# A change to a kernel

A Trainium2 kernel in raw Bass. Each change is traced through the code before it is run; then its result is given, and at the end why.

## The inputs

From the reference program:

~~~python
D_MODEL = 1024
BATCH = 1
SEQ = 1024
DEPTH = 2
CHUNK = 64
N_A_LAYERS = DEPTH // 2
N_B_LAYERS = DEPTH - N_A_LAYERS
GMLP_BLOCK = 128
GMLP_FFN = 4 * D_MODEL
GMLP_HALF = GMLP_FFN // 2
GMLP_GROUPS = 8
GMLP_GROUP_DIM = GMLP_HALF // GMLP_GROUPS
HEAD_DIM = 64
N_Q_HEADS = D_MODEL // HEAD_DIM
N_KV_HEADS = max(N_Q_HEADS // 8, 1)
Q_PER_KV = N_Q_HEADS // N_KV_HEADS
WINDOW = 128
WINDOW_CHUNKS = WINDOW // CHUNK
ROPE_THETA = 10000.0
D_FF = -(-8 * D_MODEL // (3 * 256)) * 256
EPS = 1e-6
MASK_VALUE = -1e30
kernel_name = "yoco_gmlp_swa_sink_hybrid"
_drawn_inputs = setup_inputs
def setup_inputs(seed: int = 0) -> dict:
    key = jax.random.key(seed)
    ks = jax.random.split(key, 24)
    f32 = jnp.float32
    nrm = lambda k, shape, sc: jax.random.normal(k, shape, f32) * sc
    gain = lambda k, shape: 1.0 + 0.02 * jax.random.normal(k, shape, f32)
    return {
        "x": jax.random.normal(ks[0], (BATCH, SEQ, D_MODEL), f32),
        "norm_mix_pre": gain(ks[1], (DEPTH, D_MODEL)),
        "norm_mix_post": gain(ks[2], (DEPTH, D_MODEL)),
        "norm_ffn_pre": gain(ks[3], (DEPTH, D_MODEL)),
        "norm_ffn_post": gain(ks[4], (DEPTH, D_MODEL)),
        "a_w_in": nrm(ks[5], (N_A_LAYERS, D_MODEL, GMLP_FFN), D_MODEL ** -0.5),
        "a_b_in": nrm(ks[6], (N_A_LAYERS, GMLP_FFN), 0.02),
        "a_ln_g": gain(ks[7], (N_A_LAYERS, GMLP_HALF)),
        "a_ln_b": nrm(ks[8], (N_A_LAYERS, GMLP_HALF), 0.02),
        "a_w_s": nrm(ks[9], (N_A_LAYERS, GMLP_GROUPS, GMLP_BLOCK, GMLP_BLOCK), GMLP_BLOCK ** -0.5),
        "a_b_s": gain(ks[10], (N_A_LAYERS, GMLP_GROUPS, GMLP_BLOCK)),
        "a_w_out": nrm(ks[11], (N_A_LAYERS, GMLP_HALF, D_MODEL), GMLP_HALF ** -0.5),
        "kv_norm": gain(ks[12], (D_MODEL,)),
        "w_kv": nrm(ks[13], (D_MODEL, 2 * N_KV_HEADS * HEAD_DIM), D_MODEL ** -0.5),
        "b_w_q": nrm(ks[14], (N_B_LAYERS, D_MODEL, N_Q_HEADS * HEAD_DIM), D_MODEL ** -0.5),
        "b_sinks": nrm(ks[15], (N_B_LAYERS, N_Q_HEADS), 1.0),
        "b_w_o": nrm(ks[16], (N_B_LAYERS, N_Q_HEADS * HEAD_DIM, D_MODEL), (N_Q_HEADS * HEAD_DIM) ** -0.5),
        "f_w_gate_up": nrm(ks[17], (DEPTH, D_MODEL, 2 * D_FF), D_MODEL ** -0.5),
        "f_w_down": nrm(ks[18], (DEPTH, D_FF, D_MODEL), D_FF ** -0.5),
    }
def setup_inputs(seed=0):
    import zlib
    import numpy as np
    out = dict(_drawn_inputs(seed))
    spreads = {}
    factors = {'norm_ffn_post': 3.617,
     'a_ln_g': 13.704,
     'a_ln_b': 13.962,
     'a_b_s': 12.205,
     'kv_norm': 18.281,
     'b_sinks': 64.0}
    for name, (base, spread) in spreads.items():
        noise = np.random.default_rng([zlib.crc32(name.encode()), seed]).standard_normal(out[name].shape)
        drawn = base * np.exp(spread * noise) if base else spread * noise
        out[name] = __import__('jax').numpy.asarray(drawn.astype(out[name].dtype))
    for name, factor in factors.items():
        out[name] = (out[name] * factor).astype(out[name].dtype)
    return out
~~~

## The kernel

This version passes the check below. Parts that the changes do not touch are left out, as marked.

~~~python
import numpy as np
import concourse.bass as bass
from concourse import mybir
from concourse.alu_op_type import AluOpType as ALU
F32 = mybir.dt.float32
F32R = mybir.dt.float32r
ACT = mybir.ActivationFunctionType
AX_X = mybir.AxisListType.X
ds = bass.ds
P = 128
D = 1024
S = 1024
KT = D // P
TT = S // P
HALF = 512
GMLP_FFN = 4 * D
GMLP_HALF = GMLP_FFN // 2
GROUPS = 8
PAIR = 2 * P
assert GMLP_HALF // GROUPS == PAIR
D_FF = -(-8 * D // (3 * 256)) * 256
HEAD = 64
CHUNK = 64
NCHUNK = S // CHUNK
SCALE = 1.0 / float(np.sqrt(HEAD))
EPS = 1e-6
GMLP_CHUNKS = GMLP_HALF // PAIR
FFN_CHUNKS = D_FF // PAIR
V_TILES = GMLP_HALF // P
Q_PAIRS = D // PAIR
G, U, W2 = 0, 1, 2
# ... lines 32 to 40 left out
DOWN_FFN0 = 2 * GMLP_CHUNKS
DOWN_O = DOWN_FFN0 + 2 * FFN_CHUNKS
DOWN_FFN1 = DOWN_O + 2 * Q_PAIRS
DOWN_END = DOWN_FFN1 + 2 * FFN_CHUNKS
# ... lines 45 to 51 stand in the diff
USE_FFN1 = (USE_O[0], USE_O[1] + Q_PAIRS // 2, USE_O[2] + Q_PAIRS // 2)
PROJ_V = 0
PROJ_KV = PROJ_V + 2 * V_TILES
PROJ_Q = PROJ_KV + 4
PROJ_END = PROJ_Q + 2 * (D // P)
TR_COLS = 1
TR_NORM = lambda n: TR_COLS + 2 * TT * n + (2 if n else 0)
TR_WS = TR_COLS + 2 * TT
O_ORDER = ((0, 0), (0, 1), (1, 0), (1, 1), (2, 0), (3, 0), (2, 1), (3, 1))
NKV = 2
NPAIR = 4
def wait_apart(eng, sem, value):
    eng.wait_ge(sem, value)
    eng.nop(nofuse=True)
def build_trunk(nc, x, norm_mix_pre, norm_mix_post, norm_ffn_pre, norm_ffn_post, a_w_in, a_b_in, a_ln_g,
                a_ln_b, a_w_s, a_b_s, a_w_out, kv_norm, w_kv, b_w_q, b_sinks, b_w_o, f_w_gate_up,
                f_w_down, rope_cos, rope_sin, out):
    KB = 1024
    place = {"at": -(-nc.sbuf_base // 64) * 64}
    def sb(name, shape, dtype=F32, at=None):
        size = int(np.prod(shape[1:])) * 4
        if at is None:
            at = place["at"]
            place["at"] = -(-(at + size) // 64) * 64
        t = nc.alloc_sbuf_tensor_at(name, list(shape), dtype, offset=at)
        return t
    here = lambda: place["at"]
    acc = sb("acc", [P, TT, D])
    XH = sb("XH", [P, KT, S], F32R)
# ... lines 81 to 86 stand in the diff
    raw = [sb(f"raw{s}", [P, 8 * PAIR]) for s in range(3)]
    at_hid = here()
    hidH = sb("hidH", [P, 2, HALF], F32R)
# ... lines 90 to 106 stand in the diff
    sink = sb("sink", [P, NKV, NPAIR])
    vmean = sb("vmean", [P, TT, 2])
# ... lines 109 to 114 left out
    neg_sink = sb("neg_sink", [P, NKV, NPAIR])
    a_neg = sb("a_neg", [P, NKV, NPAIR])
    a_off = sb("a_off", [P, NKV, NPAIR])
    a_snk = sb("a_snk", [P, NKV, NPAIR])
# ... lines 119 to 136 stand in the diff
    x_in = x.rearrange("a (m p) d -> (a m) p d", p=P)
    out_t = out.rearrange("a (m p) d -> (a m) p d", p=P)
# ... lines 139 to 141 left out
    sem = nc.alloc_semaphore
    loaded = [sem(f"loaded{s}") for s in range(3)]
    normed_v = sem("normed_v")
    w_ready = [sem(f"w_ready{s}") for s in range(3)]
    pool_step = sem("pool_step")
    proj_full = sem("proj_full")
    act_full = sem("act_full")
    act_ready = sem("act_ready")
    mul_full = sem("mul_full")
# ... lines 151 to 153 left out
    down_full = sem("down_full")
    down_added = sem("down_added")
    acc_zero = sem("acc_zero")
    tr_full = sem("tr_full")
    tr_hi = sem("tr_hi")
    tr_free = sem("tr_free")
# ... lines 160 to 173 left out
    ws_masked = sem("ws_masked")
    sink_loaded = sem("sink_loaded")
# ... lines 176 to 185 stand in the diff
    v_parked = sem("v_parked")
    v_stat = sem("v_stat")
    v_root = sem("v_root")
    ln_step = sem("ln_step")
    bias_done = sem("bias_done")
# ... lines 191 to 204 stand in the diff
    def f(ap):
        return ap.bitcast(F32)
    def in_tile(t, b):
        v = t[:, :].rearrange("p (k f) -> p k f", k=KT)
        return lambda k: v[:, k, b * P:(b + 1) * P]
    with nc.Block() as block:
        @block.sync
        def _(sp):
            def load_in(s, use, src, first=False):
                if not first:
                    sp.wait_ge(w_ready[s], use)
                sp.dma_start(raw[s][:, :].rearrange("p (k f) -> p k f", k=KT),
                             src.rearrange("(k p) f -> p k f", p=P)).then_inc(loaded[s], 16)
# ... lines 218 to 227 left out
            def norm_tile(n, m, par, more):
                if n:
                    sp.wait_ge(h_new, TT * (n - 1) + m + 1)
                    sp.dma_start(h_to[n][ds(m, 1)].rearrange("a p d -> (a p) d"), hout[:, par, :]).then_inc(h_stored[par], 16)
                else:
                    sp.wait_ge(rt_ready, m + 1)
                if more:
                    sp.dma_start(hin[:, par, :], h_from[n][ds(m + 2, 1)].rearrange("a p d -> (a p) d")).then_inc(h_loaded[par], 16)
            def norm(n, between=lambda: None):
# ... lines 237 to 242 left out
                for m in (TT - 2, TT - 1):
                    norm_tile(n, m, m % 2, False)
            def ffn(layer):
                use = (USE_FFN0, USE_FFN1)[layer]
                gu, down = f_w_gate_up[layer], f_w_down[layer]
                def chunk(c):
                    load_in(G, use[G] + c, gu[:, ds(c * PAIR, PAIR)])
                    load_in(U, use[U] + c, gu[:, ds(c * PAIR + D_FF, PAIR)])
                    load_down(use[W2] + c, down[ds(c * PAIR, PAIR), :])
                return chunk
            rows = sg[:, 0, 0:P]
            srcs = [norm_mix_pre[0], norm_mix_pre[1], norm_ffn_pre[0], norm_ffn_pre[1], kv_norm, a_b_in[0]]
            at = 0
            for src in srcs:
                r = src.rearrange("(k p) -> k p", p=P)
                sp.dma_start(rows[at:at + r.shape[0], :], r).then_inc(consts, 16)
# ... lines 259 to 286 left out
            def load_v(g):
                sp.dma_start(raw[U][:, :], v_dram[ds(g, 1)].rearrange("a p n -> (a p) n")).then_inc(loaded[U], 16)
                for e, src in enumerate((a_ln_g, a_ln_b)):
                    sp.dma_start(lngb[:, e, :], src[0:1, ds(g * PAIR, PAIR)].to_broadcast([P, PAIR])).then_inc(loaded[U], 16)
            sp.wait_ge(v_parked, 16 * GMLP_CHUNKS)
# ... lines 292 to 298 stand in the diff
            chunk(0)
            sp.wait_ge(prod_ready, 2 * 2 * GMLP_CHUNKS)
            norm_loads(1)
            norm(1)
            with sp.Fori(1, FFN_CHUNKS) as c:
                chunk(c)
            def load_q(s, use, j):
                sp.wait_ge(w_ready[s], use)
                for b in range(2):
                    for g in range(NKV):
                        dst = raw[s][:, :].rearrange("p (k b g f) -> p k b g f", k=KT, b=2, g=NKV)[:, :, b, g, :]
                        at = (g * 8 + j * 2 + b) * HEAD
                        src = b_w_q[0][:, at:at + HEAD].rearrange("(k p) f -> p k f", p=P)
# ... lines 312 to 325 left out
            def load_o(j):
                s = (W2, U)[j % 2]
                if j:
                    sp.wait_ge(w_ready[s], USE_O[s] + j // 2)
                else:
                    sp.wait_ge(q_done, 2 + 2 * (D // P))
                for g in range(NKV):
                    dst = raw[s][g * HEAD:(g + 1) * HEAD, :].rearrange("p (t n) -> p t n", t=2)
                    lo = g * 512 + j * 2 * HEAD
                    src = b_w_o[0][lo:lo + 2 * HEAD, :].rearrange("(t p) n -> p t n", p=HEAD)
# ... lines 336 to 346 stand in the diff
                chunk(c)
            for par in range(2):
                sp.wait_ge(h_stored[par], 16 * (TT // 2) * 3)
            norm_loads(4)
            norm(4)
            for par in range(2):
                sp.wait_ge(h_stored[par], 16 * (TT // 2) * 4)
        @block.gpsimd
        def _(pool):
            total = {"gain": 0, "split": 0}
            def body(i, rounds, uses):
                gains, done = KT * sum(u[3] is not None for u in uses), 0
                for n, (s, use, data, gain, free) in enumerate(uses):
                    pool.wait_ge(*data)
                    if gain is not None:
                        pool.nop(nofuse=True)
                        for k in range(KT):
                            r = raw[s][:, k * PAIR:(k + 1) * PAIR]
                            nc.gpsimd.tensor_scalar(r, r, cols[:, gain + k:gain + k + 1], 0.0, ALU.mult, ALU.add).then_inc(gain_step, 1)
                        done += KT
                        pool.wait_ge(gain_step, i * gains + (total["gain"] + done))
                    if free is not None:
                        pool.wait_ge(*free)
                    pool.nop(nofuse=True)
                    nc.gpsimd.tensor_scalar(WH[s][:, :], raw[s][:, :], 1.0, 0.0, ALU.mult, ALU.add).then_inc(split_step, 1)
                    pool.wait_ge(split_step, i * len(uses) + (total["split"] + n + 1))
                    nc.gpsimd.tensor_tensor(WL[s][:, :], raw[s][:, :], f(WH[s][:, :]), ALU.subtract).then_inc(w_ready[s], 1)
                total["gain"] += gains * rounds
                total["split"] += len(uses) * rounds
# ... lines 376 to 379 left out
            def zero_acc(n):
                for m in range(TT):
                    pool.wait_ge(tr_full, TR_NORM(n) + 2 * m + 2)
                    nc.gpsimd.memset(acc[:, m, :], 0.0).then_inc(acc_zero, 1)
            pool.wait_ge(tr_free, 1)
            gm = GAIN_MIX[0]
            body(0, 1, [(s, 0, (loaded[s], 16), gm, None) for s in (G, W2)])
            zero_acc(0)
            with pool.Fori(0, V_TILES // 4 - 1) as i:
                body(i, V_TILES // 4 - 1, [(s, i + 1, (loaded[s], i * 16 + 32), gm, (proj_full, i * 8 + v))
# ... lines 390 to 400 stand in the diff
            loads_q = (loads_kv[0] + 1, loads_kv[1], loads_kv[2])
            loads_o = (loads_q[0] + 2 * Q_PAIRS, loads_q[1] + 2 * Q_PAIRS, loads_q[2])
            loads_ffn1 = (loads_o[0], loads_o[1] + Q_PAIRS, loads_o[2] + Q_PAIRS)
            def ffn(layer, n, before):
                use, loads = ((USE_FFN0, loads_ffn0), (USE_FFN1, loads_ffn1))[layer]
# ... lines 406 to 414 left out
            ffn(0, 1, ((act_full, 2 * STAGE_FFN[0]), (mul_full, 2 * STAGE_FFN[0]), (down_full, DOWN_BANKS * DOWN_FFN0)))
            end_ffn0 = 2 * STAGE_FFN[1]
            body(0, 1, [(G, USE_KV[G], (loaded[G], 16 * (loads_kv[G] + 1)), GAIN_KV, (act_full, end_ffn0))])
            for j in range(Q_PAIRS):
# ... lines 419 to 463 stand in the diff
        def _(pe):
            def pair3(dst, wh, wl, xh, xl, first, last):
                nc.tensor.matmul(dst, wh, xh, start=first, stop=False)
                nc.tensor.matmul(dst, wh, xl, start=False, stop=False)
                return nc.tensor.matmul(dst, wl, xh, start=False, stop=last)
            def project(dst, s, tile, b, half):
                wh, wl = tile(WH[s], b), tile(WL[s], b)
                for k in range(KT):
                    t = slice(half * HALF, (half + 1) * HALF)
                    mm = pair3(dst, wh(k), wl(k), XH[:, k, t], XL[:, k, t], k == 0, k == KT - 1)
                return mm
            def down(n, half_of_x=None, x_pair=None, s=W2, between=lambda: None):
                for m in range(4):
                    for o in range(2):
# ... lines 478 to 480 left out
                        dst = bank[4 + q % 2][:, :]
                        for t in range(2):
                            if x_pair is None:
                                lh, ll = hidH[:, t, m * P:(m + 1) * P], hidL[:, t, m * P:(m + 1) * P]
                            else:
                                tok = slice(half_of_x * HALF + m * P, half_of_x * HALF + (m + 1) * P)
# ... lines 487 to 490 left out
                            mm = nc.tensor.matmul(dst, ll, WH[s][:, c], start=False, stop=(t == 1))
# ... lines 492 to 494 left out
            def transposes(src, dst):
                for q in range(4):
                    mm = nc.tensor.transpose(dst[:, q * P:(q + 1) * P], src[:, q * P:(q + 1) * P], ident[:, :])
                return mm
            def norm_tile(n, m):
                pe.wait_ge(rt_ready, m + (TT * n + 1))
                for q in range(2):
                    before = m * 2 + TR_NORM(n) + q - 1
                    pe.wait_ge(tr_free, max(before, TR_COLS))
                    transposes(acc[:, m, q * HALF:(q + 1) * HALF], bank[6 + q]).then_inc(tr_full, 1)
            def x_ready(n, half):
                pe.wait_ge(tr_free, TR_NORM(n) + TT * (half + 1))
            def stage_ins(stage, half, s, full, first_bank, after=lambda b: None):
                free = act_ready if first_bank == 0 else prod_ready
                for b in range(2):
                    if not (isinstance(stage, int) and stage == 0):
                        pe.wait_ge(free, stage * 2 + (b - 1))
                    project(bank[first_bank + b][:, :], s, in_tile, b, half).then_inc(full, 1)
                    after(b)
            def hidden_ready(stage):
# ... lines 515 to 531 stand in the diff
                base, dbase = STAGE_FFN[layer], (DOWN_FFN0, DOWN_FFN1)[layer]
                n = 2 * layer + 1
                for h in range(2):
                    st = c * 2 + (base + h)
                    with_norm = first and h == 0
                    if h == 0:
                        pe.wait_ge(w_ready[G], c + (use[G] + 1))
# ... lines 539 to 546 left out
            def down_step(stage, n, use, c, h):
                hidden_ready(stage)
                if h == 1:
                    pe.wait_ge(w_ready[W2], c + (use[W2] + 1))
                down(n)
            def gmlp_chunk(g, first):
                for h in range(2):
                    st = g * 2 + h
                    if h == 0:
                        pe.wait_ge(w_ready[G], g + (USE_GMLP[G] + 1))
                    stage_ins(st, h, G, act_full, 0)
# ... lines 558 to 564 stand in the diff
            nc.tensor.transpose(bank[6][:, 0:NCOLS], sg[0:NCOLS, 0, 0:P], ident[0:NCOLS, 0:NCOLS]).then_inc(tr_full, 1)
            for m in range(TT // 2):
                norm_tile(0, m)
# ... lines 568 to 613 left out
            def last_down(stage, n, norm):
# ... lines 615 to 618 left out
                if norm < 4:
                    for m in range(2 if norm == 2 else 0, TT // 2):
                        norm_tile(norm, m)
                    x_ready(norm, 0)
            last_down(STAGE_FFN[0] - 1, DOWN_FFN0 - 1, 1)
# ... lines 624 to 687 stand in the diff
                    if not known or n < NCHUNK:
                        scores(n, par, kv)
                    if not known or n >= 2:
# ... lines 691 to 715 left out
        def _(act):
# ... lines 717 to 751 left out
            def last_steps(n):
                if n:
                    act.wait_ge(down_added, DOWN_BANKS * DOWN_BEFORE_NORM[n])
# ... lines 755 to 757 left out
                if n < 4:
                    norm_step(n, TT, 0, False, True, True)
# ... lines 760 to 769 stand in the diff
                if not (first and q < 2):
                    act.wait_ge(vtr_full, idx - 1)
                act.nop(nofuse=True)
                nc.scalar.activation(sg[:, q % 2, :], bank[q % 4][:, :], ACT.Gelu_apprx_tanh,
                                     bias=cols[:, ds(i * 4 + (BIAS_IN + V_TILES + 2 * (q // 4) + q % 2), 1)]).then_inc(v_act, 1)
# ... lines 775 to 795 left out
            def gmlp(g, first):
                for h in range(2):
                    stage(g * 2 + h, ACT.Gelu_apprx_tanh, lambda b: cols[:, ds(g * 2 + (BIAS_IN + b), 1)], first and h == 0)
# ... lines 799 to 816 left out
            def plain_and_rotated(r, full, src):
                e = r % 2
                act.wait_ge(proj_full, full)
                if r >= 2:
                    act.wait_ge(q_done, r - 1)
                nc.scalar.activation(qplain[e], src[:, :], ACT.Copy)
                for q in range(4):
                    a, b = q * 32, (q ^ 1) * 32
                    op = nc.scalar.activation(qrot[e][a:a + 32, :], src[b:b + 32, :], ACT.Copy)
# ... lines 826 to 839 stand in the diff
                first = isinstance(n, int) and n == 0
                act.wait_ge(s_max, u * 3 + 3)
                if not first:
                    act.wait_ge(p_full, u - 1)
                lo = CHUNK if first else 0
                nc.scalar.activation(a_snk[:, kv, :], a_off[:, kv, :], ACT.Exp)
                for j in range(NPAIR):
# ... lines 847 to 858 stand in the diff
                r = slice(kv * HEAD, (kv + 1) * HEAD)
                nc.scalar.activation(XH[r, :, ds(n * CHUNK, CHUNK)],
                                     bank[2 + kv][r, :].rearrange("p (t c) -> p t c", t=KT), ACT.Copy).then_inc(o_hi, 1)
            def attend(n):
# ... lines 863 to 875 stand in the diff
                attend(n)
            attend(NCHUNK)
            attend(NCHUNK + 1)
            act.wait_ge(down_added, DOWN_BANKS * (DOWN_BEFORE_NORM[3] - 2))
# ... lines 880 to 883 left out
        def _(dve):
# ... lines 885 to 895 left out
            def norm_step(n, k, par, has1, has2, has3, down=None):
# ... lines 897 to 910 left out
                if two:
                    src = (hout if post else hin)[:, 1 - par, :]
# ... lines 913 to 915 left out
                if one:
# ... lines 917 to 919 left out
                    nc.vector.scalar_tensor_tensor(out=a, in0=a, scalar=rstd[:, 0:1], in1=gpost[:, :],
                                                   op0=ALU.mult, op1=ALU.mult).then_inc(scaled, 1)
                    piece(2)
                    dve.wait_ge(h_loaded[par], H_LOADS[n] + (k - par) * 8 + 16)
                    if n > 1 or not isinstance(k, int) or k > 1:
                        dve.wait_ge(h_stored[par], (k - par) * 8 + 16 * (TT // 2) * (n - 1))
                    dve.wait_ge(scaled, k + (TT * (n - 1) + 1))
                    nc.vector.tensor_tensor(hout[:, par, :], hin[:, par, :], a, ALU.add).then_inc(h_new, 1)
                    piece(3)
# ... lines 929 to 935 stand in the diff
            def first_step(n, k, down=None):
                norm_step(n, k, k % 2, True, k > 0, k > 1, down)
# ... lines 938 to 944 left out
            dve.wait_ge(tr_full, 1)
            nc.vector.tensor_copy(cols[:, :], bank[6][:, 0:NCOLS]).then_inc(tr_free, 1)
            for k in range(4):
                first_step(0, k)
            last_steps(0)
# ... lines 950 to 958 stand in the diff
                dve.wait_ge(vtr_full, idx + 1)
                h, b = (q // 2) % 2, q % 2
                if q % 4 == 0 and not (first and q == 0):
                    dve.wait_ge(v_parked, i * 32 + 4 * q)
                src = bank[6 + q % 2][:, :].rearrange("p (m d) -> p m d", m=4)
# ... lines 964 to 980 left out
            def layer_norm(g):
                dve.wait_ge(loaded[U], g * 48 + 48)
                for m in range(TT):
                    op = nc.vector.tensor_scalar(vg[:, m, :], vg[:, m, :], vmean[:, m, 0:1], vrstd[:, m:m + 1],
                                                 ALU.subtract, ALU.mult)
                op.then_inc(ln_step, 1)
                dve.wait_ge(ln_step, g * 2 + 1)
# ... lines 988 to 994 stand in the diff
            def gmlp(g, first):
                for h in range(2):
                    st = g * 2 + h
                    if not (first and h == 0):
                        add_down(g * 2 + (h - 1), half=1 - h)
                    for b in range(2):
                        dve.wait_ge(mul_full, st * 2 + (b + 1))
                        mixed = bank[2 + b][:, :].rearrange("p (m i) -> p m i", m=4)
                        nc.vector.tensor_tensor(mixed, mixed, bs[:, ds(g, 1), :].to_broadcast([P, 4, P]), ALU.add).then_inc(bias_done, 1)
                        dve.wait_ge(bias_done, st * 2 + (b + 1))
                        dve.wait_ge(act_ready, st * 2 + (b + 1))
                        nc.vector.tensor_tensor(sg[:, b, :], bank[2 + b][:, :], sg[:, b, :], ALU.mult).then_inc(prod_ready, 1)
                    for b in range(2):
                        hidden_lo(st, b)
# ... lines 1009 to 1018 left out
            def ffn(layer, zeroed):
# ... lines 1020 to 1039 left out
                chunk(FFN_CHUNKS - 1, False, last=True)
                for k in (2, 3):
# ... lines 1042 to 1060 stand in the diff
                dve.wait_ge(s_full, u + 1)
                sc = bank[kv][:, :].rearrange("p (j m) -> p j m", j=NPAIR)[:, :, lo:P]
                nc.vector.reduce_max(a_max[:, kv, :], sc, AX_X).then_inc(s_max, 1)
                dve.wait_ge(s_max, u * 3 + 1)
                nc.vector.scalar_tensor_tensor(out=a_neg[:, kv, :], in0=a_max[:, kv, :], scalar=-SCALE, in1=neg_sink[:, kv, :],
                                               op0=ALU.mult, op1=ALU.min).then_inc(s_max, 1)
                dve.wait_ge(s_max, u * 3 + 2)
                nc.vector.tensor_tensor(a_off[:, kv, :], sink[:, kv, :], a_neg[:, kv, :], ALU.add).then_inc(s_max, 1)
            def normalise(n, kv):
                u = n * NKV + kv
                dve.wait_ge(s_exp, u + 1)
                nc.vector.tensor_tensor(a_den[:, kv, :], a_sum[:, kv, :], a_snk[:, kv, :], ALU.add).then_inc(s_norm, 1)
                dve.wait_ge(s_norm, u * 3 + 1)
# ... lines 1074 to 1083 stand in the diff
                nc.vector.tensor_tensor(XL[r, :, ds(n * CHUNK, CHUNK)], bank[2 + kv][r, :].rearrange("p (t c) -> p t c", t=KT),
                                        f(XH[r, :, ds(n * CHUNK, CHUNK)]), ALU.subtract).then_inc(o_lo, 1)
            def attend(n):
                known = isinstance(n, int)
                for kv in range(NKV):
                    if not known or n < NCHUNK:
                        maxima(n, kv)
# ... lines 1091 to 1098 stand in the diff
            nc.vector.tensor_scalar(neg_sink[:, :, :], sink[:, :, :], -1.0, None, ALU.mult)
            for kv in range(NKV):
                nc.vector.memset(prob[kv][:, :, 0:CHUNK], 0.0)
# ... lines 1102 to 1118 left out
def rope_tables():
    pos = np.arange(S, dtype=np.float32)
    inv = (np.float32(1.0) / (np.float32(10000.0) ** (np.arange(0, HEAD, 2, dtype=np.float32) / np.float32(HEAD)))).astype(np.float32)
# ... lines 1122 to 1140 left out
~~~

## The check

Each version is built for the chip and then run in the instruction-level simulator with its race detector on. The run must end, and the outputs must be finite and agree with the reference within bounds. A version can fail by a data race, a semaphore race, a deadlock, NaN or inf, wrong values, a read of memory that it has not written, or a refusal by the build. The simulator fills memory that was never written with NaN and refuses most reads of bytes that still belong to an earlier tile.

## Change 1, to the kernel above

~~~diff
--- before.py
+++ after.py
@@ -45,7 +45,7 @@
 DOWN_BANKS = 8
 USE_V = (0, None, 0)
 USE_GMLP = (V_TILES // 4, 0, V_TILES // 4)
-USE_FFN0 = (USE_GMLP[0] + GMLP_CHUNKS, GMLP_CHUNKS, USE_GMLP[2] + GMLP_CHUNKS)
+USE_FFN0 = (USE_GMLP[0] + GMLP_CHUNKS, 0, USE_GMLP[2] + GMLP_CHUNKS)
 USE_KV = tuple(u + FFN_CHUNKS for u in USE_FFN0)
 USE_Q = (USE_KV[0] + 1, USE_KV[1], USE_KV[2])
 USE_O = (USE_Q[0] + Q_PAIRS // 2, USE_Q[1] + Q_PAIRS // 2, USE_Q[2])
@@ -81,6 +81,11 @@
     XL = sb("XL", [P, KT, S], F32R)
     at_w = here()
     WH = [sb(f"WH{s}", [P, 8 * PAIR], F32R) for s in range(3)]
+    prob = [sb(f"prob{k}", [P, NPAIR, P], at=at_w + 2 * KB * k) for k in range(NKV)]
+    pT = [sb(f"pT{k}", [P, HALF], at=at_w + 4 * KB + 2 * KB * k) for k in range(NKV)]
+    qc = [sb(f"qc{e}", [P, KT * CHUNK], at=at_w + 24 * KB + 2 * KB * e) for e in range(2)]
+    vc = [sb(f"vc{e}", [P, P], at=at_w + 28 * KB + KB * e) for e in range(2)]
+    vn = sb("vn", [P, TT, PAIR], at=at_w + 8 * KB)
     cosT = sb("cosT", [P, S], at=at_w + 16 * KB)
     sinT = sb("sinT", [P, S], at=at_w + 20 * KB)
     WL = [sb(f"WL{s}", [P, 8 * PAIR], F32R) for s in range(3)]
@@ -90,17 +95,17 @@
     hidL = sb("hidL", [P, 2, HALF], F32R)
     stats = sb("stats", [P, TT, V_TILES, 6], at=at_hid)
     vshift = sb("vshift", [P, TT, P], at=at_hid)
+    kz1 = sb("kz1", [P, S], at=at_hid + 4 * KB)
     sg = sb("sg", [P, 2, HALF])
     junk = sb("junk", [P, D])
     gpost = sb("gpost", [P, D])
     at_e = here()
     hin = sb("hin", [P, 2, D])
     hout = sb("hout", [P, 2, D])
-    wsH = sb("wsH", [P, GROUPS, P], F32R, at=at_e)
-    wsL = sb("wsL", [P, GROUPS, P], F32R, at=at_e + 4 * KB)
+    wsT = sb("wsT", [P, GROUPS, P], at=at_e)
     bs = sb("bs", [P, GROUPS, P], at=at_e + 8 * KB)
     lngb = sb("lngb", [P, 2, PAIR], at=at_e + 12 * KB)
-    kT = sb("kT", [P, S], at=at_e)
+    kz = [sb("kz0", [P, S], at=at_e), kz1]
     vt = sb("vt", [P, TT, P], at=at_e + 4 * KB)
     ident = sb("ident", [P, P])
     cols = sb("cols", [P, NCOLS])
@@ -119,18 +124,9 @@
     a_sum = sb("a_sum", [P, NKV, NPAIR])
     a_den = sb("a_den", [P, NKV, NPAIR])
     a_inv = sb("a_inv", [P, NKV, NPAIR])
-    qcH = [WH[1][:, e * 1024:e * 1024 + 512].rearrange("p (t c) -> p t c", t=KT) for e in range(2)]
-    qcL = [WL[1][:, e * 1024:e * 1024 + 512].rearrange("p (t c) -> p t c", t=KT) for e in range(2)]
-    kcH = [WH[1][:, e * 1024 + 512:e * 1024 + 640] for e in range(2)]
-    kcL = [WL[1][:, e * 1024 + 512:e * 1024 + 640] for e in range(2)]
-    vcH = [WH[1][:, e * 1024 + 640:e * 1024 + 768] for e in range(2)]
-    vcL = [WL[1][:, e * 1024 + 640:e * 1024 + 768] for e in range(2)]
-    pTH = [WH[0][:, k * HALF:(k + 1) * HALF] for k in range(NKV)]
-    pTL = [WL[0][:, k * HALF:(k + 1) * HALF] for k in range(NKV)]
-    prob = [raw[0][:, k * HALF:(k + 1) * HALF].rearrange("p (j m) -> p j m", j=NPAIR) for k in range(NKV)]
     qplain = [raw[2][:, e * 1024:e * 1024 + 512] for e in range(2)]
     qrot = [raw[2][:, e * 1024 + 512:(e + 1) * 1024] for e in range(2)]
-    qT = acc
+    qT = acc[:, :, :].rearrange("p m n -> p (m n)")
     bank = [nc.alloc_psum_tensor(f"bank{b}", [P, HALF], F32) for b in range(8)]
     h_dram = [nc.dram_tensor(f"h{n}", [TT, P, D], F32, kind="Internal").ap() for n in range(1, 4)]
     v_dram = nc.dram_tensor("v_park", [GMLP_CHUNKS, P, TT * PAIR], F32, kind="Internal").ap()
@@ -176,10 +172,6 @@
     bs_loaded = sem("bs_loaded")
     gain_step = sem("gain_step")
     split_step = sem("split_step")
-    q_prep_hi = sem("q_prep_hi")
-    q_prep = sem("q_prep")
-    v_prep_hi = sem("v_prep_hi")
-    v_prep = sem("v_prep")
     v_act = sem("v_act")
     vtr_full = sem("vtr_full")
     vtr_free = sem("vtr_free")
@@ -191,14 +183,16 @@
     q_copied = sem("q_copied")
     rope_step = sem("rope_step")
     q_done = sem("q_done")
+    vT_copied = sem("vT_copied")
     v_copied = sem("v_copied")
+    q_staged = sem("q_staged")
+    v_staged = sem("v_staged")
     s_full = sem("s_full")
     s_max = sem("s_max")
     s_exp = sem("s_exp")
     s_norm = sem("s_norm")
     p_full = sem("p_full")
-    p_hi = sem("p_hi")
-    p_lo = sem("p_lo")
+    p_copied = sem("p_copied")
     o_full = sem("o_full")
     o_hi = sem("o_hi")
     o_lo = sem("o_lo")
@@ -292,7 +286,7 @@
             load_v(0)
             with sp.Fori(1, GMLP_CHUNKS) as g:
                 load_in(G, g + USE_GMLP[G], w_in[:, ds(g * PAIR, PAIR)])
-                sp.wait_ge(w_ready[U], g)
+                sp.wait_ge(normed_v, g)
                 load_v(g)
                 load_down(g + USE_GMLP[W2], a_w_out[0, ds(g * PAIR, PAIR), :])
             chunk = ffn(0)
@@ -336,11 +330,9 @@
                     sp.dma_start(dst, src).then_inc(loaded[s], 16)
             for j in range(Q_PAIRS):
                 load_o(j)
-            sp.wait_ge(v_prep, NCHUNK)
+            sp.wait_ge(o_full, NKV * NCHUNK)
             norm_loads(3)
             chunk = ffn(1)
-            sp.wait_ge(s_norm, 3 * NKV * NCHUNK)
-            sp.wait_ge(p_full, NKV * NCHUNK)
             chunk(0)
             norm(3)
             with sp.Fori(1, FFN_CHUNKS) as c:
@@ -390,11 +382,10 @@
                                            for s, v in ((G, 4), (W2, 8))])
             def gmlp(g, frees):
                 return [(G, g + USE_GMLP[G], (loaded[G], (g + USE_GMLP[G]) * 16 + 16), gm, frees[0]),
-                        (U, g, (normed_v, g + 1), None, frees[1]),
-                        (W2, g + USE_GMLP[W2], (loaded[W2], (g + USE_GMLP[W2]) * 16 + 16), None, frees[2])]
-            body(0, 1, gmlp(0, ((proj_full, 2 * V_TILES - 4), None, (proj_full, 2 * V_TILES))))
+                        (W2, g + USE_GMLP[W2], (loaded[W2], (g + USE_GMLP[W2]) * 16 + 16), None, frees[1])]
+            body(0, 1, gmlp(0, ((proj_full, 2 * V_TILES - 4), (proj_full, 2 * V_TILES))))
             with pool.Fori(0, GMLP_CHUNKS - 1) as i:
-                body(i, GMLP_CHUNKS - 1, gmlp(i + 1, ((act_full, i * 4 + 4), (mul_full, i * 4 + 4),
+                body(i, GMLP_CHUNKS - 1, gmlp(i + 1, ((act_full, i * 4 + 4),
                                                       (down_full, i * 2 * DOWN_BANKS + 2 * DOWN_BANKS))))
             loads_ffn0 = (USE_FFN0[G], 3 * GMLP_CHUNKS, USE_FFN0[W2])
             loads_kv = tuple(n + FFN_CHUNKS for n in loads_ffn0)
@@ -419,45 +410,35 @@
                 s = (U, G)[j % 2]
                 free = (mul_full, end_ffn0) if j == 0 else (proj_full, PROJ_Q + 4 * (j - 1))
                 body(0, 1, [(s, USE_Q[s] + j // 2, (loaded[s], 16 * (loads_q[s] + 4 * (j // 2 + 1))), GAIN_MIX[1], free)])
-            pool.wait_ge(q_done, 2 + 2 * (D // P))
-            pool.wait_ge(v_copied, 2)
-            def prepare_q(n, par):
+            def stage_q(n, par):
                 if not isinstance(n, int) or n > 1:
                     wait_apart(pool, s_full, n * NKV - NKV)
-                first = isinstance(n, int) and n == 0
-                keys = slice(CHUNK if first else 0, P)
-                parts = [(kcH[par][:, keys], kcL[par][:, keys], kT[:, 0:CHUNK] if first else kT[:, ds(n * CHUNK - CHUNK, P)]),
-                         (qcH[par], qcL[par], qT[:, :, ds(n * CHUNK, CHUNK)])]
-                for hi, lo, src in parts:
-                    op = nc.gpsimd.tensor_copy(hi, src)
-                op.then_inc(q_prep_hi, 1)
-                wait_apart(pool, q_prep_hi, n + 1)
-                for hi, lo, src in parts:
-                    op = nc.gpsimd.tensor_tensor(lo, src, f(hi), ALU.subtract)
-                op.then_inc(q_prep, 1)
-            def prepare_v(n, par, m):
+                nc.gpsimd.tensor_copy(qc[par][:, :], qT[:, ds(n * KT * CHUNK, KT * CHUNK)]).then_inc(q_staged, 1)
+            def stage_v(n, par, m):
                 if not isinstance(n, int) or n > 1:
                     wait_apart(pool, o_full, n * NKV - NKV)
                 src = (vshift, vt)[par][:, ds(m, 1), :].rearrange("p a n -> p (a n)")
-                nc.gpsimd.tensor_copy(vcH[par], src).then_inc(v_prep_hi, 1)
-                wait_apart(pool, v_prep_hi, n + 1)
-                nc.gpsimd.tensor_tensor(vcL[par], src, f(vcH[par]), ALU.subtract).then_inc(v_prep, 1)
-            prepare_q(0, 0)
-            prepare_q(1, 1)
-            prepare_v(0, 0, 0)
-            prepare_q(2, 0)
-            prepare_v(1, 1, 0)
+                nc.gpsimd.tensor_copy(vc[par][:, :], src).then_inc(v_staged, 1)
+            pool.wait_ge(q_done, 2 + 2 * (D // P) - 2)
+            pool.wait_ge(v_copied, 2)
+            pool.wait_ge(proj_full, PROJ_END)
+            stage_q(0, 0)
+            stage_q(1, 1)
+            stage_v(0, 0, 0)
+            stage_q(2, 0)
+            stage_v(1, 1, 0)
+            pool.wait_ge(q_done, 2 + 2 * (D // P))
             with pool.Fori(1, NCHUNK // 2 - 1) as m:
-                prepare_q(m * 2 + 1, 1)
-                prepare_v(m * 2, 0, m)
-                prepare_q(m * 2 + 2, 0)
-                prepare_v(m * 2 + 1, 1, m)
-            prepare_q(NCHUNK - 1, 1)
+                stage_q(m * 2 + 1, 1)
+                stage_v(m * 2, 0, m)
+                stage_q(m * 2 + 2, 0)
+                stage_v(m * 2 + 1, 1, m)
+            stage_q(NCHUNK - 1, 1)
             for n in (NCHUNK - 2, NCHUNK - 1):
-                prepare_v(n, n % 2, n // 2)
+                stage_v(n, n % 2, n // 2)
             for j in range(Q_PAIRS):
                 s = (W2, U)[j % 2]
-                free = (o_full, NKV * NCHUNK) if j == 1 else (down_full, DOWN_BANKS * (DOWN_O + 2 * max(j - 1, 0)))
+                free = (proj_full, PROJ_Q + 12) if j == 1 else (down_full, DOWN_BANKS * (DOWN_O + 2 * max(j - 1, 0)))
                 body(0, 1, [(s, USE_O[s] + j // 2, (loaded[s], 16 * (loads_o[s] + 2 * (j // 2 + 1))), None, free)])
             ffn(1, 3, ((o_full, NKV * NCHUNK), (down_full, DOWN_BANKS * DOWN_FFN1), (down_full, DOWN_BANKS * (DOWN_FFN1 - 1))))
         @block.tensor
@@ -515,17 +496,14 @@
                 pe.wait_ge(hid_hi, stage * 2 + 2)
                 pe.wait_ge(hid_lo, stage * 2 + 2)
             def mix(stage, group, half):
-                v = lambda t: t[:, :].rearrange("p (m d) -> p m d", m=TT)
-                vh, vl = v(WH[U]), v(WL[U])
-                wg = lambda t: t[:, ds(group, 1), :].rearrange("p a i -> p (a i)")
+                wg = wsT[:, ds(group, 1), :].rearrange("p a i -> p (a i)")
                 for b in range(2):
                     if not (isinstance(stage, int) and stage == 0):
                         pe.wait_ge(prod_ready, stage * 2 + (b - 1))
                     for q in range(4):
                         m = half * 4 + q
                         dst = bank[2 + b][:, q * P:(q + 1) * P]
-                        d = slice(b * P, (b + 1) * P)
-                        mm = pair3(dst, vh[:, m, d], vl[:, m, d], wg(wsH), wg(wsL), True, True)
+                        mm = nc.tensor.matmul(dst, vn[:, m, b * P:(b + 1) * P], wg, start=True, stop=True)
                     mm.then_inc(mul_full, 1)
             def ffn_chunk(layer, c, first):
                 use = (USE_FFN0, USE_FFN1)[layer]
@@ -558,7 +536,7 @@
                     if not (first and h == 0):
                         down_step(g * 2 + (h - 1), g * 2 + (h - 1), USE_GMLP, g, h)
                     if h == 0:
-                        pe.wait_ge(w_ready[U], g + 1)
+                        pe.wait_ge(normed_v, g + 1)
                     mix(st, g, h)
             pe.wait_ge(consts, 16 * 6)
             pe.wait_ge(ident_done, 1)
@@ -624,64 +602,57 @@
             ffn(0, 1)
             last_down(STAGE_FFN[1] - 1, DOWN_O - 1, 2)
             pe.wait_ge(w_ready[G], USE_KV[G] + 1)
-            wv = [t[:, :].rearrange("p (k f) -> p k f", k=KT) for t in (WH[G], WL[G])]
             for h in range(2):
                 if h:
                     x_ready(2, 1)
-                project(bank[h][:, :], G, in_tile, 0, h).then_inc(proj_full, 1)
-                if h == 0:
-                    norm_tile(2, 4)
-                for q in range(4):
-                    tok = slice((h * 4 + q) * P, (h * 4 + q + 1) * P)
-                    dst = bank[2 + h][:, q * P:(q + 1) * P]
-                    for k in range(KT):
-                        nc.tensor.matmul(dst, XH[:, k, tok], wv[0][:, k, P:PAIR], start=(k == 0), stop=False)
-                        nc.tensor.matmul(dst, XH[:, k, tok], wv[1][:, k, P:PAIR], start=False, stop=False)
-                        mm = nc.tensor.matmul(dst, XL[:, k, tok], wv[0][:, k, P:PAIR], start=False, stop=(k == KT - 1))
-                mm.then_inc(proj_full, 1)
-                if h == 0:
-                    for m in range(5, TT):
-                        norm_tile(2, m)
+                for b in range(2):
+                    project(bank[2 * b + h][:, :], G, in_tile, b, h).then_inc(proj_full, 1)
+                    if h == 0:
+                        for m in (4 + 2 * b, 5 + 2 * b):
+                            norm_tile(2, m)
             for j in range(Q_PAIRS):
                 s = (U, G)[j % 2]
                 pe.wait_ge(w_ready[s], USE_Q[s] + j // 2 + 1)
-                for b in range(2):
-                    for h in range(2):
-                        q = 4 * j + 2 * b + h
+                for h in range(2):
+                    for b in range(2):
+                        q = 4 * j + 2 * h + b
                         if q in (2, 3):
-                            pe.wait_ge(v_copied, q - 1)
+                            pe.wait_ge(vT_copied, q - 1)
                         else:
                             pe.wait_ge(q_copied, q + 1 if q < 2 else q - 1)
-                        project(bank[2 * b + h][:, :], s, in_tile, b, h).then_inc(proj_full, 1)
+                        project(bank[2 * h + b][:, :], s, in_tile, b, h).then_inc(proj_full, 1)
+                        if q == 1:
+                            for half in range(2):
+                                pe.wait_ge(vT_copied, half + 1)
+                                transposes(sg[:, half, :], bank[6 + half]).then_inc(vtr_full, 1)
             def scores(n, par, kv):
                 u = n * NKV + kv
-                if kv == 0:
-                    pe.wait_ge(q_prep, n + 1)
                 first = isinstance(n, int) and n == 0
                 if not first:
                     pe.wait_ge(s_exp, u - 1)
-                rows = slice(kv * HEAD, (kv + 1) * HEAD)
-                keys = slice(CHUNK if first else 0, P)
+                lo = CHUNK if first else 0
+                keys = slice(0, CHUNK) if first else ds(n * CHUNK - CHUNK, P)
+                if kv == 0:
+                    pe.wait_ge(q_staged, n + 1)
                 for j in range(NPAIR):
-                    q = slice(2 * j, 2 * j + 2)
-                    dst = bank[kv][:, j * P + keys.start:(j + 1) * P]
-                    mm = pair3(dst, qcH[par][rows, q, :], qcL[par][rows, q, :], kcH[par][rows, keys], kcL[par][rows, keys], True, True)
+                    mm = nc.tensor.matmul(bank[kv][:, j * P + lo:(j + 1) * P], qc[par][:, j * P:(j + 1) * P],
+                                          kz[kv][:, keys], start=True, stop=True)
                 mm.then_inc(s_full, 1)
             def probs_back(n, kv):
                 u = n * NKV + kv
                 pe.wait_ge(s_norm, u * 3 + 3)
                 if not (isinstance(n, int) and n == 0):
-                    pe.wait_ge(p_lo, u - 1)
+                    pe.wait_ge(p_copied, u - 1)
                 for j in range(NPAIR):
                     mm = nc.tensor.transpose(bank[6 + kv][:, j * P:(j + 1) * P], prob[kv][:, j, :], ident[:, :])
                 mm.then_inc(p_full, 1)
             def values(n, par, kv):
                 u = n * NKV + kv
-                pe.wait_ge(v_prep, n + 1)
-                pe.wait_ge(p_lo, u + 1)
+                pe.wait_ge(p_copied, u + 1)
                 if not (isinstance(n, int) and n == 0):
                     pe.wait_ge(o_lo, u - 1)
-                pair3(bank[2 + kv][:, :], vcH[par], vcL[par], pTH[kv], pTL[kv], True, True).then_inc(o_full, 1)
+                pe.wait_ge(v_staged, n + 1)
+                nc.tensor.matmul(bank[2 + kv][:, :], vc[par][:, :], pT[kv][:, :], start=True, stop=True).then_inc(o_full, 1)
             def attend(n, par):
                 known = isinstance(n, int)
                 for kv in range(NKV):
@@ -760,10 +731,6 @@
                     norm_step(n, TT + 1, 1, False, False, True)
             first_steps(0, range(4))
             last_steps(0)
-            for q in range(2):
-                act.wait_ge(tr_full, TR_WS + q + 1)
-                nc.scalar.activation(wsH[:, 4 * q:4 * q + 4, :], bank[6 + q][:, :].rearrange("p (g i) -> p g i", g=4),
-                                     ACT.Copy).then_inc(tr_hi, 1)
             def v_gelu(i, q, first):
                 idx = i * 8 + q
                 act.wait_ge(proj_full, idx + 1)
@@ -826,14 +793,17 @@
                 op.then_inc(q_copied, 1)
             for h in range(2):
                 plain_and_rotated(h, PROJ_KV + 2 * h + 1, bank[h])
+                act.wait_ge(proj_full, PROJ_KV + 2 * h + 2)
+                nc.scalar.activation(sg[:, h, :], bank[2 + h][:, :], ACT.Copy).then_inc(vT_copied, 1)
+            plain_and_rotated(2, PROJ_Q + 1, bank[0])
             for h in range(2):
-                act.wait_ge(proj_full, PROJ_KV + 2 + 2 * h)
-                src = bank[2 + h][:, :].rearrange("p (m d) -> p m d", m=4)
+                act.wait_ge(vtr_full, 2 * V_TILES + h + 1)
+                src = bank[6 + h][:, :].rearrange("p (m d) -> p m d", m=4)
                 after = min(4, TT - 1 - 4 * h)
                 nc.scalar.activation(vshift[CHUNK:P, 4 * h:4 * h + 4, :], src[0:CHUNK], ACT.Copy)
                 nc.scalar.activation(vshift[0:CHUNK, 4 * h + 1:4 * h + 1 + after, :], src[CHUNK:P, 0:after, :], ACT.Copy)
                 nc.scalar.activation(vt[:, 4 * h:4 * h + 4, :], src, ACT.Copy).then_inc(v_copied, 1)
-            for q in range(2 * (D // P)):
+            for q in range(1, 2 * (D // P)):
                 plain_and_rotated(2 + q, PROJ_Q + q + 1, bank[q % 4])
             def exps(n, kv):
                 u = n * NKV + kv
@@ -847,12 +817,12 @@
                     op = nc.scalar.activation(prob[kv][:, j, lo:P], bank[kv][:, j * P + lo:(j + 1) * P], ACT.Exp,
                                               bias=a_neg[:, kv, j:j + 1], scale=SCALE, accum_out=a_sum[:, kv, j:j + 1])
                 op.then_inc(s_exp, 1)
-            def p_split(n, kv):
+            def p_copy(n, kv):
                 u = n * NKV + kv
                 act.wait_ge(p_full, u + 1)
                 if not (isinstance(n, int) and n == 0):
                     act.wait_ge(o_full, u - 1)
-                nc.scalar.activation(pTH[kv], bank[6 + kv][:, :], ACT.Copy).then_inc(p_hi, 1)
+                nc.scalar.activation(pT[kv][:, :], bank[6 + kv][:, :], ACT.Copy).then_inc(p_copied, 1)
             def o_split(n, kv):
                 u = n * NKV + kv
                 wait_apart(act, o_full, u + 1)
@@ -863,13 +833,12 @@
                 known = isinstance(n, int)
                 for kv in range(NKV):
                     if not known or 1 <= n <= NCHUNK:
-                        p_split(n - 1, kv)
+                        p_copy(n - 1, kv)
                     if not known or n < NCHUNK:
                         exps(n, kv)
                     before = n - 2 + kv
                     if not known or 0 <= before < NCHUNK:
                         o_split(before, 1 - kv)
-            act.wait_ge(q_done, 2 + 2 * (D // P))
             attend(0)
             attend(1)
             with act.Fori(2, NCHUNK) as n:
@@ -929,7 +898,7 @@
                 if has3 and pre:
                     m = k - 2
                     for q in range(2):
-                        dve.wait_ge(tr_hi, m * 2 + (TR_NORM(n) + q))
+                        dve.wait_ge(tr_hi, m * 2 + (2 * TT * n + q + 1))
                         nc.vector.tensor_tensor(XL[:, 4 * q:4 * q + 4, ds(m * P, P)],
                                                 bank[6 + q][:, :].rearrange("p (k t) -> p k t", k=4),
                                                 f(XH[:, 4 * q:4 * q + 4, ds(m * P, P)]), ALU.subtract).then_inc(tr_free, 1)
@@ -950,9 +919,8 @@
             dve.wait_ge(ws_loaded, 16)
             nc.vector.memset(gpost[0:CHUNK, :].rearrange("p (g j) -> p g j", g=GROUPS)[:, :, CHUNK:P], 0.0).then_inc(ws_masked, 1)
             for q in range(2):
-                dve.wait_ge(tr_hi, TR_WS + q)
-                nc.vector.tensor_tensor(wsL[:, 4 * q:4 * q + 4, :], bank[6 + q][:, :].rearrange("p (g i) -> p g i", g=4),
-                                        f(wsH[:, 4 * q:4 * q + 4, :]), ALU.subtract).then_inc(tr_free, 1)
+                dve.wait_ge(tr_full, TR_WS + q + 1)
+                nc.vector.tensor_copy(wsT[:, 4 * q:4 * q + 4, :], bank[6 + q][:, :].rearrange("p (g i) -> p g i", g=4)).then_inc(tr_free, 1)
             vg = raw[U][:, :].rearrange("p (m d) -> p m d", m=TT)
             def v_copy(i, q, first):
                 idx = i * 8 + q
@@ -988,7 +956,9 @@
                 lg = lambda e: lngb[:, e:e + 1, :].to_broadcast([P, TT, PAIR])
                 nc.vector.tensor_tensor(vg, vg, lg(0), ALU.mult).then_inc(ln_step, 1)
                 dve.wait_ge(ln_step, g * 2 + 2)
-                nc.vector.tensor_tensor(vg, vg, lg(1), ALU.add).then_inc(normed_v, 1)
+                if not isinstance(g, int):
+                    dve.wait_ge(mul_full, g * 4)
+                nc.vector.tensor_tensor(vn[:, :, :], vg, lg(1), ALU.add).then_inc(normed_v, 1)
             def hidden_lo(st, b):
                 dve.wait_ge(hid_hi, st * 2 + (b + 1))
                 nc.vector.tensor_tensor(hidL[:, b, :], sg[:, b, :], f(hidH[:, b, :]), ALU.subtract).then_inc(hid_lo, 1)
@@ -1042,19 +1012,28 @@
                     first_step(n, k, (dbase + 2 * FFN_CHUNKS - 1, 4 * (k - 2)))
                 last_steps(n)
             ffn(0, 2 * TT)
-            def rotate(r, e, dst, half):
+            def rotate(r, e, dsts, half):
                 t = slice(half * HALF, (half + 1) * HALF)
                 dve.wait_ge(q_copied, r + 1)
                 nc.vector.tensor_tensor(qplain[e], qplain[e], cosT[:, t], ALU.mult)
                 nc.vector.tensor_tensor(qrot[e], qrot[e], sinT[:, t], ALU.mult).then_inc(rope_step, 1)
                 dve.wait_ge(rope_step, r + 1)
-                nc.vector.tensor_tensor(dst, qplain[e], qrot[e], ALU.add).then_inc(q_done, 1)
+                for rows, dst in dsts:
+                    by_chunk = lambda a: a[rows, :].rearrange("p (n c) -> p n c", c=CHUNK)
+                    op = nc.vector.tensor_tensor(dst, by_chunk(qplain[e]), by_chunk(qrot[e]), ALU.add)
+                op.then_inc(q_done, 1)
             nc.vector.memset(vshift[0:CHUNK, 0, :], 0.0)
+            for g in range(NKV):
+                nc.vector.memset(kz[g][(1 - g) * HEAD:(2 - g) * HEAD, :], 0.0)
             dve.wait_ge(rope_loaded, 32)
             for h in range(2):
-                rotate(h, h, kT[:, h * HALF:(h + 1) * HALF], h)
+                rows = [slice(g * HEAD, (g + 1) * HEAD) for g in range(NKV)]
+                rotate(h, h, [(rows[g], kz[g][rows[g], h * HALF:(h + 1) * HALF].rearrange("p (n c) -> p n c", c=CHUNK))
+                              for g in range(NKV)], h)
+            q_by_chunk = qT.rearrange("p (n t c) -> p n t c", n=NCHUNK, t=KT)
             for q in range(2 * (D // P)):
-                rotate(2 + q, q % 2, qT[:, q // 2, (q % 2) * HALF:(q % 2 + 1) * HALF], q % 2)
+                h, tile = (q // 2) % 2, 2 * (q // 4) + q % 2
+                rotate(2 + q, q % 2, [(slice(0, P), q_by_chunk[:, h * NCHUNK // 2:(h + 1) * NCHUNK // 2, tile, :])], h)
             def maxima(n, kv):
                 u = n * NKV + kv
                 lo = CHUNK if isinstance(n, int) and n == 0 else 0
@@ -1074,10 +1053,7 @@
                 nc.vector.reciprocal(a_inv[:, kv, :], a_den[:, kv, :]).then_inc(s_norm, 1)
                 dve.wait_ge(s_norm, u * 3 + 2)
                 inv = a_inv[:, kv, :].unsqueeze(2).to_broadcast([P, NPAIR, P])
-                nc.vector.tensor_tensor(prob[kv], prob[kv], inv, ALU.mult).then_inc(s_norm, 1)
-            def p_rest(n, kv):
-                dve.wait_ge(p_hi, n * NKV + (kv + 1))
-                nc.vector.tensor_tensor(pTL[kv], bank[6 + kv][:, :], f(pTH[kv]), ALU.subtract).then_inc(p_lo, 1)
+                nc.vector.tensor_tensor(prob[kv][:, :, :], prob[kv][:, :, :], inv, ALU.mult).then_inc(s_norm, 1)
             def o_rest(n, kv):
                 dve.wait_ge(o_hi, n * NKV + (kv + 1))
                 r = slice(kv * HEAD, (kv + 1) * HEAD)
@@ -1091,8 +1067,6 @@
                     before = n - 1 + kv
                     if not known or 0 <= before < NCHUNK:
                         normalise(before, 1 - kv)
-                    if not known or 1 <= n <= NCHUNK:
-                        p_rest(n - 1, kv)
                     if not known or n >= 2:
                         o_rest(n - 2, kv)
             dve.wait_ge(sink_loaded, 16 * 4)
~~~

### Trace

1. Hunks in order.
- `USE_FFN0[U]` goes from `GMLP_CHUNKS` to 0, so the counts of `w_ready[U]` shift; KV, Q, O and FFN1 follow.
- New tiles over `WH`/`WL`: `prob`, `pT` (WH[0]), `vn` (WH[1]), `qc`, `vc` (WL[0]).
- `kz1` goes over hidL; `wsT` replaces wsH/wsL; `kz` replaces `kT`.
- Split views and their semaphores leave; `vT_copied`, `q_staged`, `v_staged`, `p_copied` arrive.
- SP waits on `normed_v` instead of `w_ready[U]` in the GMLP loop, and on `o_full` before norm 3.
- Pool: the `U` use leaves `gmlp`; staging copies replace hi/lo preparation.
- PE: single fp32 matmuls in `mix`, `scores`, `values`; the V projection, still in banks 2 and 3, now transposes through `sg`.
- ACT: copies of V^T, one `p_copy`, and the `q_done` wait goes.
- DVE: new `tr_hi` counts, `wsT` copies, `vn` output, `rotate` by chunks, zeroed halves of `kz`, no `p_rest`.

2. Bytes. Each `WH` is 8*256*4 = 8 KB: WH at 0-8, 8-16, 16-24; WL at 24-32, 32-40, 40-48. `prob` is 0-4, `pT` 4-8, `vn` 8-16 (8*256*4 = 8 KB), `qc` 24-28, `vc` 28 to 29.5 (512 bytes each at 28 and 29). `cosT`/`sinT` keep 16-24. None of the new tiles overlap each other. `kz1` takes 4-8 KB of the hid area, beside `vshift` at 0-4. No region grows.

3. `vn` in WH[1]. Does the pool write WH[U] under it? The U use is gone from `gmlp`, and the V phase uses only G and W2. The first FFN use has `(mul_full, 2 * STAGE_FFN[0])`, after every mix. A rewrite by DVE for g waits `mul_full, g * 4`, all mixes of g-1. These accesses to `vn` are ordered.

4. raw[U], which `vg` views. Who now says it is free? Before, the pool read it and raised `w_ready[U]`; now the last reader is DVE, in `nc.vector.tensor_tensor(vn[:, :, :], vg, lg(1), ALU.add).then_inc(normed_v, 1)`. SP in the loop: g = 1 waits normed_v 1, then `load_v(1)`; g = 4 waits 4; g = 7 waits 7, then `load_v(7)`. Each reload follows the reader of the previous contents, so the loop is sound. `lngb` is covered by the same wait.

5. The first load after the loop. `chunk = ffn(0)` is old line 298 and `chunk(0)` comes directly next. It runs `load_in(G, USE_FFN0[G])`, then `load_in(U, use[U] + c, ...)` with use[U] = 0, c = 0. `load_in` does `sp.wait_ge(w_ready[s], use)`, here w_ready[U] >= 0, which is true at once. Formerly the number was 8, which meant the pool had read all eight normalised tiles. Question: does anything else on SP order this DMA after layer_norm(7)?

6. SP's waits between `load_v(7)` and that DMA are two. `load_down(7 + USE_GMLP[W2])`, if its omitted body matches `load_in`, waits on w_ready[W2], raised by the pool for g = 6. `load_in(G, 12)` waits w_ready[G] >= 12, the pool's G split for g = 7. That split's frees are loaded[G] and act_full 28 (i = 6: 6*4+4). act_full 28 is the second half of g = 6, issued by PE in `stage_ins` before `down_step` and before `mix(13, ...)`.
 PE has by then needed normed_v 7 for `mix` of g = 6, never normed_v 8.

7. DVE's side. layer_norm(7) runs `dve.wait_ge(loaded[U], g * 48 + 48)` = 384, updates `vg` in place twice, then waits mul_full 28 before the last read of `vg`. mul_full 28 comes from `mix(13, ...)`, which PE issues after the act_full 28 projection. So the final read of raw[U] follows mul_full 28, while the SP write follows only act_full 28 plus the pool's G split. Neither event precedes the other. The DMA of `gu[:, ds(D_FF, PAIR)]` into raw[U] is unordered against the reads and writes of `vg`.

8. It is also unordered against `load_v(7)` itself: SP never waits on loaded[U], nor on anything that follows DVE's wait for 384. The Trainium skill's DMA page says two DMAs through one engine are not ordered and only the completion semaphore gives order. The new DMA also adds 16 to loaded[U], on which DVE waits for 384, so a semaphore hazard sits on the same spot. `sp.wait_ge(prod_ready, 2 * 2 * GMLP_CHUNKS)` would cover all of this, but it stands after `chunk(0)`. For c >= 1 the wait w_ready[U] >= c works, since the pool has read chunk c-1.

9. `tr_hi`. The two ACT copies of the spatial weights are gone, so norm n, tile m, bank q needs 16n + 2m + q + 1. The new text gives that; for n = 0 it equals the old. `wsT` is copied on tr_full TR_WS + q + 1 and still raises `tr_free` twice, so TR_NORM keeps its two.

10. KV projection. Banks are 2b + h: K in 0, 1 and V in 2, 3, in order h0b0, h0b1, h1b0, h1b1. ACT waits PROJ_KV + 2h + 1 for `bank[h]` and + 2 for `bank[2 + h]`: the counts match. PE q = 0, 1 wait q_copied 1, 2; q = 2, 3 wait vT_copied 1, 2; q = 4 waits q_copied 3, which is r = 2. PE transposes after q = 1 and ACT expects vtr_full 33 and 34 after 4*8 = 32. Banks 6 and 7 were drained under `x_ready(2, 1)`. No cycle appears.

11. Q layout. q = 4j + 2h + b gives tile 2j + b, half h; DVE's `2 * (q // 4) + q % 2` and `(q // 2) % 2` agree. For h = 0 chunks 0-7 are written, for h = 1 chunks 8-15, each [P, 8, 64] against `by_chunk`. q_done 16 covers q up to 13, so half 0 of all tiles is complete before stage_q(0..2); the rest waits 18. Staging into WL[0] could hit PE's read for j = 3, but `pool.wait_ge(proj_full, PROJ_END)` stands before it.

12. Attention. `kz` has its other 64 rows zeroed, so the 128-row contraction keeps one head group. `scores(0)` writes banks 0, 1, drained for q = 12, 13 under q_done 16. `values(0)` writes banks 2, 3 after p_copied, which ACT issues after copying q = 15. `prob` in WH[0] is zeroed by DVE after its last rotate, which follows the last projection. Reuse of `qc` waits s_full 2n-2, and of `vc` o_full 2n-2. These close.

13. Weighing. The layout and attention rewrites hold in the printed lines. The fault is the first FFN load of raw[U]: its wait is now for zero and nothing printed orders it after layer_norm(7). The missing order exists on every schedule; wrong values depend on timing. The forecast is a data race on raw[U] between SP's FFN DMA and DVE's `vg` accesses.

Verdict before the run: it fails with a data race (chance of passing: 6 in 100).

### Result

The version failed with a data race.

~~~text
RaceCondition: Single-core race (core 0)
WRITE(raw1_70) without proper synchronization with prior op WRITE(raw1_70) that updates loaded1 to 352, but this WRITE only waited on loaded1 >= 336. Both are SDMA packets (numbered per (queue, engine) ring, over the whole run, in the order their producers registered them): prior is packets on HWDGE queue of SP (qSPDynamicHW) engines 0,1,2,3,4,5,6,7,8,9,10,11,12,13,14,15 (#72 on engine 0); current is packets on HWDGE queue of SP (qSPDynamicHW) engines 0,1,2,3,4,5,6,7,8,9,10,11,12,13,14,15 (#77 on engine 0): same ring (engine 0), but no packet from #72 up to (not including) #77 carries DMB or W [cut]
Prior Instruction I-228 :  SP DMACopy out=[dt.float32@raw1_70_set:[[2048, 128], [1, 2048]], R64[SP_bcreg0_lo:SP_bcreg0_hi]] in=[dt.float32@v_park_set:R[SP_tmp_226][[2048, 128], [1, 2048]], R64[SP_bcreg0_lo:SP_bcreg0_hi]] queue=qSPDynamicHW mode=Copy oob_is_err=True cce_op=AluOpType.bypass single_packet=False ant_dge_precooked=True  update:S[loaded1]+=16
Current Instruction I-242 :  SP DMACopy wait:S[w_ready1]>=0 out=[dt.float32@raw1_70_set:[[2048, 128], [256, 8], [1, 256]]] in=[dt.float32@in_f_w_gate_up_set+2816:[[5632, 128], [720896, 8], [1, 256]]] queue=qSPDynamicHW mode=Copy oob_is_err=True cce_op=AluOpType.bypass single_packet=False ant_dge_precooked=True  update:S[loaded1]+=16
~~~

## Trying a fix

Step 5 found it. I-242, waiting on w_ready1 >= 0, is `chunk(0)`'s U load; I-228 is `load_v(7)`'s v_park read, which raises loaded1 from 336 to 352. The order lost with `USE_FFN0[U]` = 0 must come from normed_v 8.

~~~diff
--- before.py
+++ after.py
@@ -291,4 +291,5 @@
                 load_down(g + USE_GMLP[W2], a_w_out[0, ds(g * PAIR, PAIR), :])
             chunk = ffn(0)
+            sp.wait_ge(normed_v, GMLP_CHUNKS)
             chunk(0)
             sp.wait_ge(prod_ready, 2 * 2 * GMLP_CHUNKS)
~~~

`normed_v` 8 comes with the last read of `vg`, after DVE has seen loaded1 at 384, so it orders the FFN load after all three loads of group 7 and every `vg` access. No cycle is expected: layer_norm(7) and mul_full 28 need no FFN weights, and later U loads wait on real pool splits. The remaining risk is a fault hidden further on, in the KV layout, the staging or the attention, where several bodies are not printed. Chance of passing: 85 in 100.

The patched version passed the check.

The run confirms that one wait on `normed_v` for `GMLP_CHUNKS` cures the fault and that nothing behind it fails the check; the patched version was not run on a chip. The layouts, counts and single matmuls of the change are kept. Standing before `chunk(0)`, the wait also holds the G load into `raw[G]`, which needs no such order, so the overlap of that load with `layer_norm(7)` is given up. A wait between the G and U loads would keep it (not run).

## Why change 1 failed

The rule comes from the Trainium skill's DMA page: a DMA that reads or writes bytes which an earlier one writes is not ordered behind that write by the engine or queue they share; a wait on the earlier one's completion, be it direct or through an engine that has waited, gives that order.

In the passing kernel the count `GMLP_CHUNKS` gave that order, since Pool raised `w_ready[U]` for the eighth time only after it had read the last normalised tile.

A chip could be harmed too (not run). Gate-up weights could land in `raw[U]` while the copy or `layer_norm(7)` still uses it.

The trace in hindsight. The forecast before the run was right. Step 5 decided it with the zero wait, and step 6 showed that SP's remaining waits stop short of `normed_v` 8. Step 8 names the reported pair. Step 13 ends on the `vg` accesses instead, a second conflict with the same missing order, which the single message does not name.

Recounted, 384 in step 7, `w_ready[G]` 12 and `act_full` 28 in step 6, `vtr_full` 33 and 34 in step 10, and `q_done` 16 in step 11 all hold.

Step 6 rested on the omitted body of `load_down`, and said so. The patched version keeps the layouts and counts closed in steps 9 to 12 and passes, which settles those doubts for the simulator only.

To carry over. When a change removes the engine step that raised a buffer's "free" semaphore, check every later load into that buffer, including the first one of the next phase, and treat a wait for zero as no wait. Where no other wait orders that load, give it a wait on the new last reader.
